# A change to a kernel

A Trainium2 kernel in Tile. Each change is traced through the code before it is run; then its result is given, and at the end why.

## The reference

~~~python
import math
import jax, jax.numpy as jnp
from jax import lax
import numpy as np
D_MODEL = 1024
BATCH = 1
SEQ = 256
DEPTH = 2
CHUNK = 64
N_MIXERS = 2
D_FF = 2816
S5_WIDTH = D_MODEL
S5_GROUP_CH = 16
S5_GROUPS = S5_WIDTH // S5_GROUP_CH
S5_STATE = 64
DT_MIN = 0.001
DT_MAX = 0.1
GMLP_BLOCK = 128
GMLP_WIDTH = D_MODEL
GMLP_HEADS = 8
GMLP_HEAD_CH = GMLP_WIDTH // GMLP_HEADS
DN_ALPHA = (2.0 * DEPTH) ** 0.25
DN_BETA = (8.0 * DEPTH) ** -0.25
LN_EPS = 1e-5
N_S5_LAYERS = (DEPTH + 1) // 2
N_GMLP_LAYERS = DEPTH // 2
kernel_name = "hybrid_s5_gmlp_macaron_deepnorm"
def _layernorm(x, g, b):
    xf = x.astype(jnp.float32)
    mu = jnp.mean(xf, axis=-1, keepdims=True)
    var = jnp.mean(jnp.square(xf - mu), axis=-1, keepdims=True)
    y = (xf - mu) * lax.rsqrt(var + LN_EPS)
    return (y * g.astype(jnp.float32) + b.astype(jnp.float32)).astype(x.dtype)
def _swiglu(x, w_in, w_out):
    gate, up = jnp.split(x @ w_in, 2, axis=-1)
    return (jax.nn.silu(gate) * up) @ w_out
def _complex_linear_combine(earlier, later):
    a1r, a1i, b1r, b1i = earlier
    a2r, a2i, b2r, b2i = later
    ar = a2r * a1r - a2i * a1i
    ai = a2r * a1i + a2i * a1r
    br = a2r * b1r - a2i * b1i + b2r
    bi = a2r * b1i + a2i * b1r + b2i
    return (ar, ai, br, bi)
def _s5_mixer(x, w_in, a_re, a_im, log_dt, b_re, b_im, c_re, c_im, d, w_glu, b_glu, w_out):
    f32 = jnp.float32
    bsz, seq, _ = x.shape
    u = (x @ w_in).astype(f32)
    ug = u.reshape(bsz, seq, S5_GROUPS, S5_GROUP_CH)
    ar = a_re.astype(f32)
    ai = a_im.astype(f32)
    dt = jnp.exp(log_dt.astype(f32))[:, None]
    mag = jnp.exp(ar * dt)
    lam_r = mag * jnp.cos(ai * dt)
    lam_i = mag * jnp.sin(ai * dt)
    den = ar * ar + ai * ai
    coef_r = ((lam_r - 1.0) * ar + lam_i * ai) / den
    coef_i = (lam_i * ar - (lam_r - 1.0) * ai) / den
    br = b_re.astype(f32)
    bi = b_im.astype(f32)
    bbar_r = coef_r[..., None] * br - coef_i[..., None] * bi
    bbar_i = coef_r[..., None] * bi + coef_i[..., None] * br
    bu_r = jnp.einsum('blgc,gpc->lbgp', ug, bbar_r)
    bu_i = jnp.einsum('blgc,gpc->lbgp', ug, bbar_i)
    lam_r_seq = jnp.broadcast_to(lam_r[None, None], (seq, 1, S5_GROUPS, S5_STATE))
    lam_i_seq = jnp.broadcast_to(lam_i[None, None], (seq, 1, S5_GROUPS, S5_STATE))
    _, _, h_r, h_i = lax.associative_scan(
        _complex_linear_combine, (lam_r_seq, lam_i_seq, bu_r, bu_i), axis=0)
    y = (jnp.einsum('lbgp,gcp->blgc', h_r, c_re.astype(f32))
         - jnp.einsum('lbgp,gcp->blgc', h_i, c_im.astype(f32)))
    y = y.reshape(bsz, seq, S5_WIDTH) + d.astype(f32) * u
    y = jax.nn.gelu(y)
    z = y * jax.nn.sigmoid(y @ w_glu.astype(f32) + b_glu.astype(f32))
    return z.astype(x.dtype) @ w_out
def _chunk_causal_block_mask():
    pos = jnp.arange(GMLP_BLOCK)
    return (pos[None, :] // CHUNK) <= (pos[:, None] // CHUNK)
def _gmlp_mixer(x, w_in, b_in, ln_g, ln_b, w_s, b_s, w_out):
    bsz, seq, _ = x.shape
    z = jax.nn.gelu(x @ w_in + b_in)
    u, v = jnp.split(z, 2, axis=-1)
    v = _layernorm(v, ln_g, ln_b)
    v = v.reshape(bsz, seq // GMLP_BLOCK, GMLP_BLOCK, GMLP_HEADS, GMLP_HEAD_CH)
    w = jnp.where(_chunk_causal_block_mask()[None], w_s, jnp.zeros((), w_s.dtype))
    s = jnp.einsum('hij,bnjhc->bnihc', w, v) + jnp.transpose(b_s)[:, :, None]
    gated = u * s.reshape(bsz, seq, GMLP_WIDTH)
    return gated @ w_out
def setup_inputs(seed: int = 0) -> dict:
    key = jax.random.key(seed)
    ks = jax.random.split(key, 32)
    f32 = jnp.float32
    nrm = lambda k, shape, scale: jax.random.normal(k, shape, f32) * scale
    x = jax.random.normal(ks[0], (BATCH, SEQ, D_MODEL), f32)
    ln_g = 1.0 + nrm(ks[1], (DEPTH, 3, D_MODEL), 0.02)
    ln_b = nrm(ks[2], (DEPTH, 3, D_MODEL), 0.02)
    ffn_w_in = nrm(ks[3], (DEPTH, 2, D_MODEL, 2 * D_FF), D_MODEL ** -0.5)
    ffn_w_out = nrm(ks[4], (DEPTH, 2, D_FF, D_MODEL), DN_BETA * D_FF ** -0.5)
    na = N_S5_LAYERS
    s5_w_in = nrm(ks[5], (na, D_MODEL, S5_WIDTH), D_MODEL ** -0.5)
    s5_a_re = -0.5 + nrm(ks[6], (na, S5_GROUPS, S5_STATE), 0.01)
    s5_a_im = (math.pi * jnp.arange(S5_STATE, dtype=f32))[None, None] + nrm(ks[7], (na, S5_GROUPS, S5_STATE), 0.01)
    s5_log_dt = jax.random.uniform(ks[8], (na, S5_GROUPS), f32, math.log(DT_MIN), math.log(DT_MAX))
    s5_b_re = nrm(ks[9], (na, S5_GROUPS, S5_STATE, S5_GROUP_CH), (2.0 * S5_GROUP_CH) ** -0.5)
    s5_b_im = nrm(ks[10], (na, S5_GROUPS, S5_STATE, S5_GROUP_CH), (2.0 * S5_GROUP_CH) ** -0.5)
    s5_c_re = nrm(ks[11], (na, S5_GROUPS, S5_GROUP_CH, S5_STATE), (2.0 * S5_STATE) ** -0.5)
    s5_c_im = nrm(ks[12], (na, S5_GROUPS, S5_GROUP_CH, S5_STATE), (2.0 * S5_STATE) ** -0.5)
    s5_d = nrm(ks[13], (na, S5_WIDTH), 1.0)
    s5_w_glu = nrm(ks[14], (na, S5_WIDTH, S5_WIDTH), S5_WIDTH ** -0.5)
    s5_b_glu = nrm(ks[15], (na, S5_WIDTH), 0.02)
    s5_w_out = nrm(ks[16], (na, S5_WIDTH, D_MODEL), DN_BETA * S5_WIDTH ** -0.5)
    nb = N_GMLP_LAYERS
    g_w_in = nrm(ks[17], (nb, D_MODEL, 2 * GMLP_WIDTH), D_MODEL ** -0.5)
    g_b_in = nrm(ks[18], (nb, 2 * GMLP_WIDTH), 0.02)
    g_ln_g = 1.0 + nrm(ks[19], (nb, GMLP_WIDTH), 0.02)
    g_ln_b = nrm(ks[20], (nb, GMLP_WIDTH), 0.02)
    g_w_s = nrm(ks[21], (nb, GMLP_HEADS, GMLP_BLOCK, GMLP_BLOCK), GMLP_BLOCK ** -0.5)
    g_b_s = 1.0 + nrm(ks[22], (nb, GMLP_HEADS, GMLP_BLOCK), 0.1)
    g_w_out = nrm(ks[23], (nb, GMLP_WIDTH, D_MODEL), DN_BETA * GMLP_WIDTH ** -0.5)
    return {
        "x": x, "ln_g": ln_g, "ln_b": ln_b, "ffn_w_in": ffn_w_in, "ffn_w_out": ffn_w_out,
        "s5_w_in": s5_w_in, "s5_a_re": s5_a_re, "s5_a_im": s5_a_im, "s5_log_dt": s5_log_dt,
        "s5_b_re": s5_b_re, "s5_b_im": s5_b_im, "s5_c_re": s5_c_re, "s5_c_im": s5_c_im,
        "s5_d": s5_d, "s5_w_glu": s5_w_glu, "s5_b_glu": s5_b_glu, "s5_w_out": s5_w_out,
        "g_w_in": g_w_in, "g_b_in": g_b_in, "g_ln_g": g_ln_g, "g_ln_b": g_ln_b,
        "g_w_s": g_w_s, "g_b_s": g_b_s, "g_w_out": g_w_out,
    }
def reference(x, ln_g, ln_b, ffn_w_in, ffn_w_out,
              s5_w_in, s5_a_re, s5_a_im, s5_log_dt, s5_b_re, s5_b_im, s5_c_re, s5_c_im,
              s5_d, s5_w_glu, s5_b_glu, s5_w_out,
              g_w_in, g_b_in, g_ln_g, g_ln_b, g_w_s, g_b_s, g_w_out):
    h = x
    for i in range(DEPTH):
        h = _layernorm(DN_ALPHA * h + 0.5 * _swiglu(h, ffn_w_in[i, 0], ffn_w_out[i, 0]), ln_g[i, 0], ln_b[i, 0])
        j = i // N_MIXERS
        if i % N_MIXERS == 0:
            mix = _s5_mixer(h, s5_w_in[j], s5_a_re[j], s5_a_im[j], s5_log_dt[j], s5_b_re[j], s5_b_im[j],
                            s5_c_re[j], s5_c_im[j], s5_d[j], s5_w_glu[j], s5_b_glu[j], s5_w_out[j])
        else:
            mix = _gmlp_mixer(h, g_w_in[j], g_b_in[j], g_ln_g[j], g_ln_b[j], g_w_s[j], g_b_s[j], g_w_out[j])
        h = _layernorm(DN_ALPHA * h + mix, ln_g[i, 1], ln_b[i, 1])
        h = _layernorm(DN_ALPHA * h + 0.5 * _swiglu(h, ffn_w_in[i, 1], ffn_w_out[i, 1]), ln_g[i, 2], ln_b[i, 2])
    return h
_drawn_inputs = setup_inputs
def setup_inputs(seed=0):
    import zlib
    import numpy as np
    out = dict(_drawn_inputs(seed))
    spreads = {}
    factors = {'s5_a_re': 64.0,
     's5_a_im': 63.552,
     's5_log_dt': 64.0,
     's5_b_re': 64.0,
     's5_b_im': 64.0,
     's5_c_re': 64.0,
     's5_c_im': 64.0,
     's5_b_glu': 37.341,
     'g_b_in': 7.719,
     'g_ln_g': 27.301,
     'g_ln_b': 27.253,
     'g_b_s': 4.431}
    for name, (base, spread) in spreads.items():
        noise = np.random.default_rng([zlib.crc32(name.encode()), seed]).standard_normal(out[name].shape)
        drawn = base * np.exp(spread * noise) if base else spread * noise
        out[name] = __import__('jax').numpy.asarray(drawn.astype(out[name].dtype))
    for name, factor in factors.items():
        out[name] = (out[name] * factor).astype(out[name].dtype)
    return out
~~~

## The kernel

This version passes the check below. Parts that the changes do not touch are left out, as marked.

~~~python
import math
from contextlib import ExitStack
import concourse.bass as bass
import concourse.tile as tile
from concourse import mybir
from concourse.masks import make_identity
from concourse._compat import with_exitstack
F32 = mybir.dt.float32
F32R = mybir.dt.float32r
I32 = mybir.dt.int32
AF = mybir.ActivationFunctionType
ALU = mybir.AluOpType
PSUM = bass.MemoryType.PSUM
P = 128
D = 1024
KD = D // P
SEQ = 256
DFF = 2816
FC = 256
NCH = DFF // FC
ALPHA = math.sqrt(2.0)
EPS = 1e-5
HEADS = 8
PAIRS = 32
CT = 8
T = 4
NS = SEQ // T
TWO_PI = (6.28125, 0.0019350051879882812, 3.019916050561733e-07)
LN2 = (0.693359375, -2.12194440e-4)
ROUND = 1.5 * 2.0 ** 23
SUB = 2048
SUBS = (("ffn", 0, 0), ("s5", 0, 1), ("ffn", 0, 2), ("ffn", 1, 0), ("gmlp", 1, 1), ("ffn", 1, 2))
N_SPLIT = 5
N_RAW = 3
N_Q = 6
N_SMALL = 18
class Stream:
    def __init__(self, nc, raw_pool, split_pool):
        self.nc, self.raw_pool, self.split_pool = nc, raw_pool, split_pool
        self.specs, self.raws, self.parts = [], {}, {}
        self.n_loaded = self.n_split = self.n_done = 0
        self.background = []
        self.limit = None
    def add(self, *parts):
        self.specs.append(parts)
        return len(self.specs) - 1
    def load(self):
        i = self.n_loaded
        raw = self.raw_pool.tile([P, SUB], F32, tag="raw", name=f"raw{i}")
        for dst, src in self.specs[i]:
            self.nc.sync.dma_start(out=dst(raw), in_=src)
        self.raws[i] = raw
        self.n_loaded += 1
    def next_block(self):
        i = self.n_split
        if i == self.n_loaded:
            self.load()
        raw = self.raws.pop(i)
        hi = self.split_pool.tile([P, SUB], F32R, tag="hi", name=f"hi{i}")
        lo = self.split_pool.tile([P, SUB], F32R, tag="lo", name=f"lo{i}")
        self.parts[i] = (hi, lo)
        self.n_split += 1
        return raw, hi, lo
    def split(self, pieces=1, eng=None):
        nc = self.nc
        eng = eng or [nc.vector]
        raw, hi, lo = self.next_block()
        w = SUB // pieces
        for p in range(pieces):
            s = slice(p * w, (p + 1) * w)
            nc.scalar.copy(hi[:, s], raw[:, s])
            eng[p % len(eng)].tensor_tensor(lo[:, s], raw[:, s], hi[:, s].bitcast(F32), op=ALU.subtract)
    def split_slowly(self):
        nc = self.nc
        raw, hi, lo = self.next_block()
        nc.scalar.copy(hi, raw)
        def rest(s):
            nc.vector.tensor_tensor(lo[:, s], raw[:, s], hi[:, s].bitcast(F32), op=ALU.subtract)
        return [lambda s=slice(p, p + SUB // 2): rest(s) for p in (0, SUB // 2)]
    def fill(self):
        end = len(self.specs) if self.limit is None else self.limit
        while self.n_loaded < end and self.n_loaded - self.n_split < N_RAW:
            self.load()
    def tick(self, n=1, pieces=1, eng=None):
        while n and self.n_split < len(self.specs) and self.n_split - self.n_done < N_SPLIT:
            self.split(pieces, eng)
            self.fill()
            n -= 1
        if self.background:
            self.background.pop(0)()
    def get(self, i):
        while self.n_split <= i:
            assert self.n_split - self.n_done < N_SPLIT
            self.tick()
        return self.parts[i]
    def done(self, i):
        self.parts.pop(i)
        self.n_done += 1
@with_exitstack
def hybrid(ctx: ExitStack, tc: tile.TileContext, a: dict, out: bass.AP, subs=SUBS):
    nc = tc.nc
    pool = lambda name, bufs, **kw: ctx.enter_context(tc.tile_pool(name=name, bufs=bufs, **kw))
    const = pool("const", 1)
    raw_p = pool("raw", N_RAW)
    split_p = pool("split", N_SPLIT)
    xt_p = pool("xt", 1)
    g_p = pool("g", 2)
    gt_p = pool("gt", 7)
    ln_p = pool("ln", 1)
    st_p = pool("st", 2)
    mm_p = pool("mm", 4, space=PSUM)
    acc_p = pool("acc", 4, space=PSUM)
    ident = const.tile([P, P], F32, name="ident")
    make_identity(nc, ident)
    zero = const.tile([P, P], F32R, name="zero")
    nc.gpsimd.memset(zero.bitcast(F32), 0.0)
    mhalf = const.tile([P, 1], F32, name="mhalf")
    nc.gpsimd.memset(mhalf, -0.5)
    h = [const.tile([P, D], F32, name=f"h{t}") for t in range(2)]
    xt = xt_p.tile([P, 2, 2, KD, P], F32R, name="xt")
    xth, xtl = ([xt[:, t, j] for t in range(2)] for j in range(2))
    ws = Stream(nc, raw_p, split_p)
    def transpose_split(src, hi, lo, n, perm=False):
        ps = mm_p.tile([P, 512], F32, tag="mm", name="tps")
        for j in range(n):
            nc.tensor.transpose(ps[:, j * P:(j + 1) * P], src[:, j * P:(j + 1) * P], ident)
        v = ps[:, :n * P].rearrange("p (n t) -> p n t", n=n)
        if perm:
            v = v.rearrange("p n (k t) -> p n t k", t=T)
            hi, lo = (x.rearrange("p n (t k) -> p n t k", t=T) for x in (hi, lo))
        nc.scalar.copy(hi, v)
        nc.vector.tensor_tensor(lo, v, hi.bitcast(F32), op=ALU.subtract)
    def make_xt(t, perm=False):
        for g in range(2):
            s = slice(4 * g, 4 * g + 4)
            transpose_split(h[t][:, 512 * g:512 * g + 512], xth[t][:, s], xtl[t][:, s], 4, perm)
    def mm3(ps, xh, xl, wh, wl, start, stop):
        nc.tensor.matmul(ps, xh, wh, start=start, stop=False)
        nc.tensor.matmul(ps, xh, wl, start=False, stop=False)
        nc.tensor.matmul(ps, xl, wh, start=False, stop=stop)
    def mm3t(ps, wh, wl, k, start, stop):
        xh, xl = (xt[:, :, j, k] for j in range(2))
        nc.tensor.matmul(ps, wh, xh, start=start, stop=False)
        nc.tensor.matmul(ps, wh, xl, start=False, stop=False)
        nc.tensor.matmul(ps, wl, xh, start=False, stop=stop)
    def load_ln(li, si, eng):
        g = ln_p.tile([P, D], F32, tag="gam", name="gam")
        b = ln_p.tile([P, D], F32, tag="bet", name="bet")
        eng.dma_start(out=g, in_=a["ln_g"][li, si:si + 1, :].broadcast_to([P, D]))
        eng.dma_start(out=b, in_=a["ln_b"][li, si:si + 1, :].broadcast_to([P, D]))
        return g, b
    def rstd_of(mv, eps):
        rstd = st_p.tile([P, 2], F32, tag="rstd", name="rstd")
        nc.gpsimd.tensor_scalar(rstd[:, 0:1], mv[:, 1:2], eps, 1.0, op0=ALU.add, op1=ALU.mult)
        nc.gpsimd.tensor_tensor(rstd[:, 1:2], rstd[:, 0:1], mhalf, op=ALU.pow)
        return rstd[:, 1:2]
    def normalize(dst, src, mv, rstd, g, b):
        for n in range(2):
            s = slice(512 * n, 512 * n + 512)
            nc.vector.scalar_tensor_tensor(src[:, s], in0=src[:, s], scalar=mv[:, 0:1], in1=g[:, s], op0=ALU.subtract, op1=ALU.mult)
        for n in range(2):
            s = slice(512 * n, 512 * n + 512)
            nc.vector.scalar_tensor_tensor(dst[:, s], in0=src[:, s], scalar=rstd, in1=b[:, s], op0=ALU.mult, op1=ALU.add)
    def layernorm(t, acc, gb, hscale, eps):
        r = ln_p.tile([P, D], F32, tag="r", name="r", bufs=2)
        st = st_p.tile([P, 2, 6], F32, tag="bst", name="bst")
        for n in range(2):
            s = slice(512 * n, 512 * n + 512)
            nc.vector.scalar_tensor_tensor(r[:, s], in0=h[t][:, s], scalar=hscale, in1=acc[n], op0=ALU.mult, op1=ALU.add)
            nc.vector.bn_stats(st[:, n], r[:, s])
        mv = st_p.tile([P, 2], F32, tag="mv", name="mv")
        nc.vector.bn_aggr(mv, st)
        normalize(h[t], r, mv, rstd_of(mv, eps), *gb)
    def add_cols(w, col, width):
        ids = []
        for kh in range(2):
            src = w[512 * kh:512 * kh + 512, col:col + width].rearrange("(k p) n -> p k n", p=P)
            ids.append(ws.add((lambda raw: raw.rearrange("p (k n) -> p k n", k=4), src)))
        return ids
    def add_rows(w, row):
        src = w[row:row + 256, :].rearrange("(k p) n -> p k n", p=P)
        return ws.add((lambda raw: raw.rearrange("p (k n) -> p k n", k=2), src))
    def in_mm(ids, t, ps, ks):
        for k in ks:
            wh, wl = ws.get(ids[k // 4])
            s = slice(512 * (k % 4), 512 * (k % 4) + 512)
            mm3(ps, xth[t][:, k], xtl[t][:, k], wh[:, s], wl[:, s], k == 0, k == KD - 1)
    def done(ids):
        for i in ids:
            ws.done(i)
    def new_acc():
        return [acc_p.tile([P, 512], F32, tag="acc", name="acc") for _ in range(2)]
    def close(li, si, acc, blocks, mm, before, hscale, eps, first, last):
        gb = load_ln(li, si, nc.sync if first else nc.gpsimd)
        for t in range(2):
            for j, b in enumerate(blocks):
                before(t, j)
                for n, kt in [(0, 0), (0, 1), (1, 0), (1, 1)]:
                    mm(j, t, n, kt, acc[t][n])
                if t == 1:
                    ws.done(b)
                    if j == 0:
                        ws.tick()
                elif j < len(blocks) - 1:
                    ws.tick()
            if t == 1 and not last:
                make_xt(0, next_kind[li, si] == "s5")
                ws.tick(1, 2, [nc.gpsimd, nc.vector])
            layernorm(t, acc[t], gb, hscale, eps)
            if last:
                for n in range(2):
                    s = slice(512 * n, 512 * n + 512)
                    (nc.sync, nc.scalar)[n].dma_start(out=out[0, P * t:P * t + P, s], in_=h[t][:, s])
    def plan_ffn(li, fi, fine):
        w_in, w_out = a["ffn_w_in"][li, fi], a["ffn_w_out"][li, fi]
        ids = {"in": {}, "out": {}}
        def add_in(c):
            ids["in"][c] = []
            for kh in range(2):
                parts = []
                step = 2 if fine and c == 0 else 4
                for k in range(0, 4, step):
                    for g in range(2):
                        col = g * DFF + c * FC
                        row = 512 * kh + P * k
                        src = w_in[row:row + P * step, col:col + FC].rearrange("(k p) n -> p k n", p=P)
                        dst = lambda raw, g=g, k=k, step=step: raw.rearrange("p (k g n) -> p k g n", k=4, g=2)[:, k:k + step, g, :]
                        parts.append((dst, src))
                ids["in"][c].append(ws.add(*parts))
        add_in(0)
        add_in(1)
        for c in range(2, NCH):
            add_in(c)
            ids["out"][c - 2] = add_rows(w_out, (c - 2) * FC)
        for c in (NCH - 2, NCH - 1):
            ids["out"][c] = add_rows(w_out, c * FC)
        return ids
    def ffn(ids, li, si, first, last):
        acc = [None, None]
        gts = {}
        pend = []
        def new_gt(c, m):
            if (c, m) not in gts:
                gts[c, m] = gt_p.tile([P, 2, SEQ], F32R, tag="gt", name="gt")
            return gts[c, m]
        def finish_g():
            while pend:
                c, t, g = pend.pop(0)
                ps = mm_p.tile([P, 2, P], F32, tag="mm", name="tps")
                for m in range(2):
                    nc.tensor.transpose(ps[:, m], g[:, m * P:(m + 1) * P], ident)
                for m in range(2):
                    hi, lo = (new_gt(c, m)[:, j, P * t:P * t + P] for j in range(2))
                    nc.scalar.copy(hi, ps[:, m])
                    nc.vector.tensor_tensor(lo, ps[:, m], hi.bitcast(F32), op=ALU.subtract)
        def in_act(c, t, ps):
            sgg = g_p.tile([P, 2, FC], F32, tag="sgg", name="sgg")
            sg, g = sgg[:, 0], sgg[:, 1]
            nc.scalar.activation(sg, ps[:, :FC], AF.Silu)
            nc.vector.tensor_tensor(g, ps[:, FC:], sg, op=ALU.mult)
            pend.append((c, t, g))
        def step_in(c, t):
            ps = mm_p.tile([P, 512], F32, tag="mm", name="ips")
            in_mm(ids["in"][c], t, ps, range(4))
            if t:
                finish_g()
            ws.tick()
            in_mm(ids["in"][c], t, ps, range(4, KD))
            in_act(c, t, ps)
            if t == 1:
                done(ids["in"][c])
            ws.tick()
        def chunk_in(c):
            for m in range(2):
                ps = mm_p.tile([P, 2, SEQ], F32, tag="mm", name="ips")
                for g in range(2):
                    for k in range(KD):
                        wh, wl = ws.get(ids["in"][c][k // 4])
                        s = slice(512 * (k % 4) + FC * g + P * m, 512 * (k % 4) + FC * g + P * m + P)
                        mm3t(ps[:, g], wh[:, s], wl[:, s], k, k == 0, k == KD - 1)
                    if (m, g) == (1, 1):
                        done(ids["in"][c])
                    if g:
                        act_t(c, m, ps)
                    if (m, g) == (0, 1):
                        finish_g()
                    ws.tick()
        def act_t(c, m, ps):
            sgg = g_p.tile([P, 2, SEQ], F32, tag="sgg", name="sgg")
            sg, g = sgg[:, 0], sgg[:, 1]
            x = new_gt(c, m)
            nc.scalar.activation(sg, ps[:, 0], AF.Silu)
            nc.vector.tensor_tensor(g, ps[:, 1], sg, op=ALU.mult)
            nc.scalar.copy(x[:, 0], g)
            nc.vector.tensor_tensor(x[:, 1], g, x[:, 0].bitcast(F32), op=ALU.subtract)
        def start_in():
            i = ids["in"][0]
            ps = [mm_p.tile([P, 512], F32, tag="mm", name="ips") for _ in range(2)]
            make_xt(0)
            ws.tick(1, 4)
            in_mm(i, 0, ps[0], range(4))
            make_xt(1)
            ws.tick(1, 4)
            in_mm(i, 1, ps[1], range(4))
            in_mm(i, 0, ps[0], range(4, KD))
            in_mm(i, 1, ps[1], range(4, KD))
            ws.tick(2)
            for t in range(2):
                in_act(0, t, ps[t])
            done(i)
        def mm_out(c, t, n, kt, ps):
            gh, gl = (gts[c, kt][:, j, P * t:P * t + P] for j in range(2))
            wh, wl = ws.get(ids["out"][c])
            s = slice(D * kt + 512 * n, D * kt + 512 * n + 512)
            mm3(ps, gh, gl, wh[:, s], wl[:, s], c == 0 and kt == 0, c == NCH - 1 and kt == 1)
        def step_out(c, t):
            if c == 0:
                acc[t] = new_acc()
            for kt in range(2):
                for n in range(2):
                    mm_out(c, t, n, kt, acc[t][n])
            if t == 1:
                ws.done(ids["out"][c])
            ws.tick()
        if first:
            start_in()
            chunk_in(1)
        else:
            step_in(0, 0)
            step_in(1, 0)
            make_xt(1)
            step_in(0, 1)
            step_in(1, 1)
        for c in range(2, NCH):
            chunk_in(c)
            if c < NCH - 1:
                step_out(c - 2, 0)
                step_out(c - 2, 1)
        c0 = NCH - 3
        close(li, si, acc, [ids["out"][c] for c in range(c0, NCH)], lambda j, t, n, kt, ps: mm_out(c0 + j, t, n, kt, ps),
              lambda t, j: None, 2 * ALPHA, 4 * EPS, first, last)
    def close_mixer(ids, li, si, before, hscale, eps, first, last):
        def mm(j, t, n, kt, ps):
            wh, wl = ws.get(ids[j])
            k = 2 * j + kt
            s = slice(D * kt + 512 * n, D * kt + 512 * n + 512)
            mm3(ps, xth[t][:, k], xtl[t][:, k], wh[:, s], wl[:, s], k == 0, k == KD - 1)
        close(li, si, [new_acc(), new_acc()], ids, mm, before, hscale, eps, first, last)
    def plan_gmlp():
        cols = [add_cols(a["g_w_in"][0], c, 512) for c in (1024, 1536, 0, 512)]
        return cols, [add_rows(a["g_w_out"][0], 256 * b) for b in range(4)]
    def load_gmlp(pool):
        row = lambda ap: ap.broadcast_to([P, ap.shape[-1]])
        b_v = pool.tile([P, D], F32, name="b_v")
        nc.gpsimd.dma_start(out=b_v, in_=row(a["g_b_in"][0:1, D:2 * D]))
        vg = pool.tile([P, D], F32, name="vg")
        nc.gpsimd.dma_start(out=vg, in_=row(a["g_ln_g"][0:1, :]))
        vb = pool.tile([P, D], F32, name="vb")
        nc.gpsimd.dma_start(out=vb, in_=row(a["g_ln_b"][0:1, :]))
        b_u = load_column(pool, a["g_b_in"][0, 0:D], "b_u")
        b_s = pool.tile([P, HEADS, P], F32, name="b_s")
        nc.gpsimd.dma_start(out=b_s.rearrange("p h i -> p (h i)"), in_=row(a["g_b_s"].rearrange("o h i -> o (h i)")))
        w_s = pool.tile([P, HEADS, P], F32, name="w_s")
        nc.gpsimd.dma_start(out=w_s, in_=a["g_w_s"][0].rearrange("h i j -> i h j"))
        w_st = pool.tile([P, HEADS, P], F32, name="w_st")
        return b_v, vg, vb, b_u, b_s, w_s, w_st
    def prepare_gmlp(par):
        w_s, w_st = par[5:]
        for q in range(2):
            ps = mm_p.tile([P, 512], F32, tag="mm", name="wps")
            for j in range(4):
                nc.tensor.transpose(ps[:, j * P:(j + 1) * P], w_s[:, 4 * q + j], ident)
            nc.scalar.copy(w_st[:, 4 * q:4 * q + 4], ps.rearrange("p (h i) -> p h i", h=4))
        nc.gpsimd.memset(w_st[64:128, :, 0:64], 0.0)
    def gmlp(plan, par, pool, li, si, first, last):
        cols, rows = plan
        b_v, vg, vb, b_u, b_s, _, w_st = par
        v = [pool.tile([P, D], F32, name=f"v{t}") for t in range(2)]
        u = [pool.tile([P, SEQ], F32, name=f"u{h}") for h in range(HEADS)]
        def step_v(c, t):
            ps = mm_p.tile([P, 512], F32, tag="mm", name="zps")
            in_mm(cols[c], t, ps, range(4))
            ws.tick()
            in_mm(cols[c], t, ps, range(4, KD))
            z = v[t][:, 512 * c:512 * c + 512]
            nc.vector.tensor_tensor(z, ps, b_v[:, 512 * c:512 * c + 512], op=ALU.add)
            nc.scalar.activation(z, z, AF.Gelu_apprx_tanh)
            if t == 1:
                done(cols[c])
            ws.tick()
        def step_u(hd):
            ids = cols[2 + hd // 4]
            ps = mm_p.tile([P, SEQ], F32, tag="mm", name="zps")
            for k in range(KD):
                wh, wl = ws.get(ids[k // 4])
                s = slice(512 * (k % 4) + P * (hd % 4), 512 * (k % 4) + P * (hd % 4) + P)
                mm3t(ps, wh[:, s], wl[:, s], k, k == 0, k == KD - 1)
            nc.scalar.activation(u[hd], ps, AF.Gelu_apprx_tanh, bias=b_u[:, hd:hd + 1])
            if hd % 4 == 3:
                done(ids)
            ws.tick()
        def norm_v(t):
            st = st_p.tile([P, 2, 6], F32, tag="bst", name="bst")
            for n in range(2):
                nc.vector.bn_stats(st[:, n], v[t][:, 512 * n:512 * n + 512])
            mv = st_p.tile([P, 2], F32, tag="mv", name="mv")
            nc.vector.bn_aggr(mv, st)
            normalize(v[t], v[t], mv, rstd_of(mv, EPS), vg, vb)
        def spatial(hd):
            ps = mm_p.tile([P, 2, 2, P], F32, tag="mm", name="sps")
            for j in range(2):
                for t in range(2):
                    nc.tensor.matmul(ps[:, j, t], v[t][:, (hd + j) * P:(hd + j + 1) * P], w_st[:, hd + j], start=True, stop=True)
            for j in range(2):
                us = u[hd + j].rearrange("p (t i) -> p t i", t=2)
                x = g_p.tile([P, 2, P], F32, tag="sgg", name="x")
                nc.vector.tensor_tensor(x, ps[:, j], b_s[:, hd + j].unsqueeze(1).broadcast_to([P, 2, P]), op=ALU.add)
                nc.vector.tensor_tensor(us, us, x, op=ALU.mult)
        def split_g(hd):
            us = u[hd].rearrange("p (t i) -> p t i", t=2)
            nc.scalar.copy(xt[:, :, 0, hd], us)
            nc.vector.tensor_tensor(xt[:, :, 1, hd], us, xt[:, :, 0, hd].bitcast(F32), op=ALU.subtract)
        step_v(0, 0)
        step_v(1, 0)
        make_xt(1)
        norm_v(0)
        step_v(0, 1)
        step_v(1, 1)
        norm_v(1)
        for hd in range(HEADS):
            step_u(hd)
            if hd >= 4 and hd % 2:
                spatial(hd - 5)
        spatial(4)
        for hd in range(4):
            split_g(hd)
        spatial(6)
        def before(t, j):
            if t == 0 and j in (1, 2):
                for hd in (2 * j + 2, 2 * j + 3):
                    split_g(hd)
        close_mixer(rows, li, si, before, ALPHA, EPS, first, last)
    def load_column(pool, src, name):
        t = pool.tile([P, CT], F32, name=name)
        with nc.allow_non_contiguous_dma(reason="1024 values, transposed"):
            nc.sync.dma_start(out=t, in_=src.rearrange("(j p) -> p j", p=P))
        return t
    def plan_s5():
        cols = [add_cols(a["s5_w_in"][0], c, 512) for c in (0, 512)]
        glu = [add_rows(a["s5_w_glu"][0], 256 * b) for b in range(4)]
        return cols, glu, [add_rows(a["s5_w_out"][0], 256 * b) for b in range(4)]
    def prepare_s5(sm, qp, dram):
        V, G = nc.vector, nc.gpsimd
        MUL, ADD, SUB = ALU.mult, ALU.add, ALU.subtract
        small = lambda name: sm.tile([P, PAIRS], F32, tag="sm", name=name, bufs=N_SMALL)
        big = lambda name, shape: qp.tile(shape, F32, tag="q", name=name)
        over = lambda x, n: x.unsqueeze(len(x.shape)).broadcast_to([*x.shape, n])
        def tt(e, o, x, y, op):
            e.tensor_tensor(o, x, y, op=op)
            return o
        def ts(e, o, x, s1, op0, s2, op1):
            e.tensor_scalar(o, x, s1, s2, op0=op0, op1=op1)
            return o
        load = nc.sync.dma_start
        m4 = sm.tile([P, PAIRS], F32, name="m4")
        val, zs = {}, []
        res = {"m4": m4, "rows": dram.tile([CT, P, 2, 4, P], F32, name="rows"), "tc": dram.tile([CT, P, D], F32, name="tc")}
        def loads():
            val["raw"] = sm.tile([PAIRS, 2, P], F32, tag="s5t", name="s5a")
            for j, nm in enumerate(("s5_a_re", "s5_a_im")):
                load(out=val["raw"][:, j], in_=a[nm][0].rearrange("(q g) p -> q (g p)", g=2))
            val["ldt"] = small("ldt")
            with nc.allow_non_contiguous_dma(reason="64 values"):
                for g in range(2):
                    src = a["s5_log_dt"].rearrange("o (q g) -> g o q", g=2)[g]
                    load(out=val["ldt"][64 * g:64 * g + 64, :], in_=src.broadcast_to([64, PAIRS]))
            res["d"] = load_column(sm, a["s5_d"][0], "s5d")
            res["bg"] = load_column(sm, a["s5_b_glu"][0], "s5bg")
# ... lines 479 to 497 left out
        def exp_end(name):
            for e in val["e"]:
                V.tensor_scalar(e.bitcast(I32), e.bitcast(I32), 23, None, op0=ALU.logical_shift_left)
                tt(G, val[name], val[name], e, MUL)
        def turn_a():
            ps = mm_p.tile([P, 512], F32, tag="mm", name="aps")
            for j in range(2):
                nc.tensor.transpose(ps[:, PAIRS * j:PAIRS * j + PAIRS], val["raw"][:, j], ident[:PAIRS, :PAIRS])
            for j, nm in enumerate(("ar", "ai")):
                val[nm] = small(nm)
                nc.scalar.copy(val[nm], ps[:, PAIRS * j:PAIRS * j + PAIRS])
            exp(val["ldt"], "dt")
        def angle():
            exp_end("dt")
            th, n, x = tt(G, small("th"), val["ai"], val["dt"], MUL), small("n"), small("x")
            ts(G, n, th, 1.0 / (2.0 * math.pi), MUL, ROUND, ADD)
            ts(G, n, n, -ROUND, ADD, 1.0, MUL)
            for part in TWO_PI:
                ts(G, x, n, -part, MUL, 0.0, ADD)
                tt(G, th, th, x, ADD)
            ts(G, th, th, 3.1415925, ALU.min, -3.1415925, ALU.max)
            val["th"] = th
        def magnitude():
            exp(tt(G, small("adr"), val["ar"], val["dt"], MUL), "mag")
        def sines():
            cs, sn = small("cs"), small("sn")
            nc.scalar.activation(cs, val["th"], AF.Sin, scale=0.5)
            nc.scalar.activation(sn, val["th"], AF.Sin)
            val["cs"], val["sn"] = cs, sn
            exp_end("mag")
# ... lines 528 to 566 left out
        def spread():
            cq = val["fac"][:, T:].rearrange("p a b c -> p (a b c)").rearrange("p (r j s) -> p r j s", r=2, s=4)
            for t in range(T):
                for sq in range(4):
                    G.tensor_copy(cq[32 * t:32 * t + 32, :, :, sq], val["cf"][t][32 * sq:32 * sq + 32])
            val["cq"] = cq
        def seed():
            zc, zn = zs[-1] if zs else (val["cs"], val["sn"])
            oc, os, t1, t2 = small("zc"), small("zs"), small("zt"), small("zu")
            tt(G, t1, zn, zn, MUL)
# ... lines 577 to 587 left out
        def grow(x, level, z):
            L = 1 << level
# ... lines 590 to 592 left out
            if "tmp" not in val:
                val["tmp"] = sm.tile([P, 256], F32, tag="s5t", name="s5t")
# ... lines 595 to 601 left out
        def base_table(level):
            if level == 0:
                val["base"] = ln_p.tile([P, 2, PAIRS, 16], F32, tag="gam", name="base")
                G.memset(val["base"][:, 0, :, 0:1], 1.0)
                G.memset(val["base"][:, 1, :, 0:1], 0.0)
            grow(val["base"], level, zs[level + 1])
        def table(ct, level):
            q = slice(4 * ct, 4 * ct + 4)
            if level == 4:
                val["tb"] = gt_p.tile([P, 2, 4, NS], F32, tag="gt", name="tb")
                for j in range(2):
                    G.tensor_copy(val["tb"][:, j, :, 0:16], val["base"][:, j, q])
            grow(val["tb"], level, [z[:, q] for z in zs[level + 1]])
            if level == 5:
                G.dma_start(out=res["tc"][ct, :, 0:512], in_=val["tb"].rearrange("p j q k -> p (j q k)"))
        def load_b(j):
            nm = ("s5_b_re", "s5_b_im")[j]
            bq = val["bq", j] = qp.tile([P, PAIRS, 4, 16], F32, tag="c", name=f"bq{j}", bufs=2)
            src = a[nm][0].rearrange("(q g) (b p) c -> g b p q c", g=2, b=2)
            for sq in range(4):
                load(out=bq[0:32, :, sq], in_=src[sq // 2, sq % 2])
        def copy_b(j, n):
            nc.scalar.copy(val["bq", j][n:2 * n], val["bq", j][0:n])
        def b_rows(j, part):
            if "s" not in val:
                val["s"] = ln_p.tile([P, 8, 4, 2, 16], F32, tag="bet", name="s")
                V.memset(val["s"], 0.0)
            h = slice(8 * part, 8 * part + 8)
            prod = big("prod", [P, 2, 8, 4, 16])
            for i in range(2):
                tt(V, prod[:, i], val["bq", i][:, h], over(val["cq"][:, i ^ j, h], 16), MUL)
            for g in range(2):
                x = slice(2 * g, 2 * g + 2)
                tt(V, val["s"][:, :, x, g], prod[:, 0, :, x], prod[:, 1, :, x], (SUB, ADD)[j])
        def b_turn(j, part):
            w = big("w", [P, 8, P])
            V.transpose(w.rearrange("p j s -> p (j s)"), val["s"].rearrange("p j s g c -> p (j s g c)"))
            load(out=res["rows"][2 * part:2 * part + 2, :, j].rearrange("t p q s -> p t q s"),
                 in_=w.rearrange("p (t q) s -> p t q s", t=2))
        def b_load():
            b = val["b"] = big("b", [P, 2, PAIRS, 16])
            for j, nm in enumerate(("s5_b_re", "s5_b_im")):
                load(out=b[:, j], in_=a[nm][0].rearrange("(q g) p c -> (g p) q c", g=2))
            val["bar"] = [ln_p.tile([P, PAIRS, 2, 16], F32, tag="r", name=f"bar{j}", bufs=2) for j in range(2)]
            for x in val["bar"]:
                G.memset(x, 0.0)
        def b_bar(j):
            prod = big("prod", [P, 2, PAIRS, 16])
            for i in range(2):
                tt(V, prod[:, i], val["b"][:, i], over(val["cf"][T - 1][:, i ^ j], 16), MUL)
            for g in range(2):
                s = slice(64 * g, 64 * g + 64)
                tt(V, val["bar"][j][s, :, g], prod[s, 0], prod[s, 1], (SUB, ADD)[j])
        def c_load(j):
            cz = val["cz", j] = big(f"cz{j}", [P, PAIRS, 32])
            V.memset(cz, 0.0)
            src = a[("s5_c_re", "s5_c_im")[j]][0].rearrange("(q g) c (b p) -> g b c q p", g=2, b=2)
            for sq in range(4):
                r = 32 * sq + 16 * (sq // 2)
                load(out=cz[r:r + 16], in_=src[sq // 2, sq % 2])
        def c_turn(j):
            x = qp.tile([P, 2, PAIRS, 32], F32, tag="c", name=f"cm{j}", bufs=2)
            val["c", 0, j], val["c", 1, j] = x[:, 0], x[:, 1]
            res["c", j] = x
            V.transpose(x[:, 0].rearrange("p q c -> p (q c)"), val["cz", j].rearrange("p q c -> p (q c)"))
            if j:
                V.tensor_scalar(x[:, 0], x[:, 0], -1.0, None, op0=MUL)
# ... lines 669 to 682 left out
        def k_products(d):
            if d == 0:
                val["k"] = big("k", [P, CT, 3, 32])
                res["k"] = dram.tile([P, CT * 3 * 32], F32, name="kd")
            n = 2 if d == 0 else 1
            ps = mm_p.tile([P, CT, n, 32], F32, tag="mm", name="kps")
# ... lines 689 to 695 left out
            if d:
                nc.gpsimd.dma_start(out=res["k"], in_=val["k"].rearrange("p t d c -> p (t d c)"))
        def call(f, *args):
            return lambda: f(*args)
        none = lambda: None
# ... lines 701 to 718 left out
    def s5(plan, res, qp, li, si, first, last):
        cols, glu, rows = plan
        V, G = nc.vector, nc.gpsimd
        MUL, ADD, SUB = ALU.mult, ALU.add, ALU.subtract
        y = [ln_p.tile([P, 4, SEQ], F32, tag="r", name="y", bufs=2) for _ in range(2)]
        uu = [qp.tile([P, 16, 2, NS // 2], F32, tag="q", name="uu") for _ in range(2)]
        w = [qp.tile([P, 2, 4, P], F32, tag="q", name="w") for _ in range(2)]
        tcs = [qp.tile([P, D], F32, tag="q", name="tc") for _ in range(2)] + [ln_p.tile([P, D], F32, tag="gam", name="tc")]
        buf, pend = {}, []
        def buffers():
            buf["yps"] = [mm_p.tile([P, 512], F32, tag="mm", name="yps")[:, 0:SEQ] for _ in range(2)]
        def early_buffers():
            t = [gt_p.tile([P, 2, 4, NS], F32, tag="gt", name="rot") for _ in range(7)]
            buf.update(p=t[0:2], v=t[2], s=t[3], o=t[4:6], h=t[6],
                       pps=[mm_p.tile([P, 2, 4, NS], F32, tag="mm", name="pps") for _ in range(2)])
        def step(c, t, mid=lambda: None):
            ps = acc_p.tile([P, 512], F32, tag="acc", name="ups")
            in_mm(cols[c], t, ps, range(4))
            mid()
            in_mm(cols[c], t, ps, range(4, KD))
            ut = g_p.tile([P, 512], F32, tag="sgg", name="ut")
            nc.scalar.copy(ut, ps)
            V.transpose(uu[c][:, :, t], ps.rearrange("p (q c) -> p q c", c=32))
            pend.append((c, t, ut))
            if t == 1:
                done(cols[c])
        def turn_u():
            c, t, ut = pend.pop(0)
            ps = acc_p.tile([P, 4, P], F32, tag="acc", name="tu")
            for j in range(4):
                nc.tensor.transpose(ps[:, j], ut[:, P * j:P * j + P], ident)
            dst = y[c].rearrange("p j (t h k) -> p j t h k", t=T, h=2)[:, :, :, t]
            nc.scalar.copy(dst, ps.rearrange("p j (t k) -> p j t k", t=T))
        def load_w(ct):
            nc.sync.dma_start(out=w[ct % 2], in_=res["rows"][ct])
        def load_tc(ct):
            nc.sync.dma_start(out=tcs[ct % 3], in_=res["tc"][ct])
        def inject(ct):
            ps = buf["pps"][ct % 2]
            for j in range(2):
                for q in range(4):
                    rhs = uu[ct // 4][:, 4 * (ct % 4) + q].rearrange("p h k -> p (h k)")
                    nc.tensor.matmul(ps[:, j, q], w[ct % 2][:, j, q], rhs, start=True, stop=True)
        def turned(dst, src, ct):
            tab = tcs[ct % 3][:, 0:512].rearrange("p (j q k) -> p j q k", j=2, q=4)
            for j in range(2):
                V.tensor_tensor(dst[j], src, tab[:, j].unsqueeze(1).broadcast_to([P, 2, 4, NS]), op=MUL)
        def sums(dst, src, ops):
            c, s = src
            for j in range(2):
                x, z = (c[:, 0], s[:, 1]) if j == 0 else (c[:, 1], s[:, 0])
                G.tensor_tensor(dst[:, j], x, z, op=ops[j])
        def scan(ct):
            for j in range(2):
                for q in range(4):
                    f = res["m4"][:, 4 * ct + q:4 * ct + q + 1].broadcast_to([P, NS])
                    V.tensor_tensor_scan(buf["s"][:, j, q], f, buf["v"][:, j, q], 0.0, op0=MUL, op1=ADD)
        def read_out(ct):
# ... lines 777 to 789 left out
            for t in range(T - 1):
                for j in range(2):
                    for q in range(4):
                        c = res["c", j][:, 1, 4 * ct + q] if t == 0 else c2[:, t - 1, j, q]
                        nc.tensor.matmul(ps[qs[q], t, 1:NS], c, x[:, j, q, 0:NS - 1], start=False, stop=t == T - 2 and j == 1,
                                         tile_position=(0, 32 * q))
        def activate(ct):
            yc = y[ct // 4][:, ct % 4]
            V.scalar_tensor_tensor(yc, in0=yc, scalar=res["d"][:, ct:ct + 1], in1=buf["yps"][ct % 2], op0=MUL, op1=ADD)
            nc.scalar.activation(yc, yc, AF.Gelu_apprx_tanh)
            nc.scalar.copy(yx(ct, 0), yc.rearrange("p (t k) -> p t k", t=2))
        def yx(ct, j):
            return xt[:, :, j, ct]
        def split_y(ct):
            yc = y[ct // 4][:, ct % 4]
            G.tensor_tensor(yx(ct, 1), yc.rearrange("p (t k) -> p t k", t=2), yx(ct, 0).bitcast(F32), op=SUB)
        acc = []
        def open_gate():
            for _ in range(4):
                x = acc_p.tile([P, 2, 256], F32, tag="acc", name="gacc")
                nc.tensor.matmul(x.rearrange("p n t -> p (n t)"), zero, zero.unsqueeze(1).broadcast_to([P, 4, P]), start=True, stop=False)
                acc.append(x)
        def gate(ct):
            wh, wl = ws.get(glu[ct // 2])
            yh, yl = (yx(ct, j) for j in range(2))
            for n in range(CT):
                s = slice(D * (ct % 2) + P * n, D * (ct % 2) + P * n + P)
                o = acc[n // 2][:, n % 2]
                nc.tensor.matmul(o, wh[:, s], yh, start=False, stop=False)
                nc.tensor.matmul(o, wh[:, s], yl, start=False, stop=False)
                nc.tensor.matmul(o, wl[:, s], yh, start=False, stop=ct == CT - 1 and n % 2 == 1)
            if ct % 2:
                ws.done(glu[ct // 2])
        def half(n):
            return (buf["p"][0], buf["p"][1], buf["v"], buf["s"])[n // 2][:, n % 2].rearrange("p q k -> p (q k)")
        def tanh(n):
            nc.scalar.activation(half(n), acc[n // 2][:, n % 2], AF.Tanh, bias=res["bg"][:, n:n + 1], scale=0.5)
        def finish(n):
            x = half(n)
            z = buf["o"][n % 2][:, 0].rearrange("p q k -> p (q k)")
            V.scalar_tensor_tensor(z.rearrange("p (k t) -> p t k", t=T), in0=x.rearrange("p (t k) -> p t k", t=T), scalar=1.0,
                                   in1=y[n // 4][:, n % 4].rearrange("p (t k) -> p t k", t=T), op0=ADD, op1=MUL)
            z = z.rearrange("p (t k) -> p t k", t=2)
            nc.scalar.copy(yx(n, 0), z)
            V.tensor_tensor(yx(n, 1), z, yx(n, 0).bitcast(F32), op=SUB)
        ws.limit = glu[-1] + 1
# ... lines 836 to 845 left out
        def start():
            early_buffers()
            inject(0)
            load_w(2)
            turned(buf["p"], buf["pps"][0], 0)
            sums(buf["v"], buf["p"], (ADD, SUB))
            turn_u()
            scan(0)
            turned(buf["o"], buf["s"], 0)
            sums(buf["h"], buf["o"], (SUB, ADD))
        step(1, 1, start)
        kd = ln_p.tile([P, CT, 3, 32], F32, tag="bet", name="kd")
        nc.sync.dma_start(out=kd.rearrange("p t d c -> p (t d c)"), in_=res["k"])
        load_tc(2)
        later = []
        slow = lambda: later.extend(ws.split_slowly())
        rest = lambda: later.pop(0)() if later else None
        slow()
        buffers()
        for i in range(CT + 2):
# ... lines 866 to 888 left out
                activate(i - 1)
                split_y(i - 1)
            rest()
            if i == 1:
                ws.limit = None
            ws.fill()
            if i in (0, 1, 2, 3, 4, 5, 7):
                slow()
        while later:
            rest()
        tanh(0)
        for n in range(CT):
            if n + 1 < CT:
                tanh(n + 1)
            finish(n)
        close_mixer(rows, li, si, lambda t, j: None, 2 * ALPHA, 4 * EPS, first, last)
    next_kind = {x[1:]: y[0] for x, y in zip(subs, subs[1:])}
    with tc.manual_schedule():
        plans = []
        for n, (kind, li, si) in enumerate(subs):
            if kind == "ffn":
                plans.append(plan_ffn(li, si // 2, n == 0))
            elif kind == "gmlp":
                plans.append(plan_gmlp())
            else:
                plans.append(plan_s5())
        nc.sync.dma_start(out=h[0], in_=a["x"][0, 0:P, :])
        ws.load()
        nc.sync.dma_start(out=h[1], in_=a["x"][0, P:2 * P, :])
        ws.fill()
        kinds = [k for k, _, _ in subs]
        if kinds[0] != "ffn":
            make_xt(0, kinds[0] == "s5")
        stack = None
        for n, (kind, li, si) in enumerate(subs):
            first, last = n == 0, n == len(subs) - 1
            nxt = kinds[n + 1] if kind == "ffn" and not last else kind
            if nxt != "ffn":
                if stack is None:
                    stack = ExitStack()
                    if nxt == "gmlp":
                        gm = stack.enter_context(tc.tile_pool(name="gm", bufs=1))
                        par = load_gmlp(gm)
                        ws.background += [lambda: None] * 12 + [lambda: prepare_gmlp(par)]
                    else:
                        sm = stack.enter_context(tc.tile_pool(name="sm", bufs=1))
                        qp = stack.enter_context(tc.tile_pool(name="qp", bufs=N_Q))
                        dr = stack.enter_context(tc.tile_pool(name="dr", bufs=1, space=bass.MemoryType.DRAM))
# ... lines 937 to 941 left out
            if kind == "ffn":
                ffn(plans[n], li, si, first, last)
            elif kind == "gmlp":
                gmlp(plans[n], par, gm, li, si, first, last)
            else:
                s5(plans[n], res, qp, li, si, first, last)
            if kind != "ffn":
                stack.close()
                stack = None
_INS = ["x", "ln_g", "ln_b", "ffn_w_in", "ffn_w_out", "s5_w_in", "s5_a_re", "s5_a_im", "s5_log_dt", "s5_b_re", "s5_b_im",
        "s5_c_re", "s5_c_im", "s5_d", "s5_w_glu", "s5_b_glu", "s5_w_out", "g_w_in", "g_b_in", "g_ln_g", "g_ln_b",
        "g_w_s", "g_b_s", "g_w_out"]
def kernel(**inputs):
# ... lines 955 to 959 left out
    for name in _INS:
        v = _np.ascontiguousarray(inputs[name])
        arrays[f"in_{name}"] = v
        aps[name] = nc.dram_tensor(f"in_{name}", v.shape, mybir.dt.from_np(v.dtype), kind="ExternalInput").ap()
    out = nc.dram_tensor("out_0", (1, SEQ, D), F32, kind="ExternalOutput").ap()
    with tile.TileContext(nc) as tc:
        hybrid(tc, aps, out)
    r = _run(nc, [arrays], core_ids=[0])
    return r.results[0]["out_0"]
~~~

## The check

Each version is built for the chip and then run in the instruction-level simulator with its race detector on. The run must end, and the outputs must be finite and agree with the reference within bounds. A version can fail by a data race, a semaphore race, a deadlock, NaN or inf, wrong values, a read of memory that it has not written, or a refusal by the build. The simulator fills memory that was never written with NaN and refuses most reads of bytes that still belong to an earlier tile. Tile gives a tile its slot at its first write; tiles of one tag take their slots in the order in which the code first writes them, while other ready work may be reordered; a deadlock over slots is found when the kernel is built.

## Change 1, to the kernel above

~~~diff
--- before.py
+++ after.py
@@ -200,7 +200,7 @@
                 if t == 1:
                     ws.done(b)
                     if j == 0:
-                        ws.tick()
+                        ws.tick(1, 2, [nc.gpsimd, nc.vector])
                 elif j < len(blocks) - 1:
                     ws.tick()
             if t == 1 and not last:
@@ -345,7 +345,13 @@
             k = 2 * j + kt
             s = slice(D * kt + 512 * n, D * kt + 512 * n + 512)
             mm3(ps, xth[t][:, k], xtl[t][:, k], wh[:, s], wl[:, s], k == 0, k == KD - 1)
-        close(li, si, [new_acc(), new_acc()], ids, mm, before, hscale, eps, first, last)
+        acc = [new_acc(), new_acc()]
+        for t in range(2):
+            for n, kt in [(0, 0), (0, 1), (1, 0), (1, 1)]:
+                mm(0, t, n, kt, acc[t][n])
+        ws.done(ids[0])
+        ws.tick()
+        close(li, si, acc, ids[1:], lambda j, *args: mm(j + 1, *args), before, hscale, eps, first, last)
     def plan_gmlp():
         cols = [add_cols(a["g_w_in"][0], c, 512) for c in (1024, 1536, 0, 512)]
         return cols, [add_rows(a["g_w_out"][0], 256 * b) for b in range(4)]
@@ -382,12 +388,14 @@
             in_mm(cols[c], t, ps, range(4))
             ws.tick()
             in_mm(cols[c], t, ps, range(4, KD))
+            if t == 1:
+                done(cols[c])
+            ws.tick()
+            return c, t, ps
+        def act_v(c, t, ps):
             z = v[t][:, 512 * c:512 * c + 512]
             nc.vector.tensor_tensor(z, ps, b_v[:, 512 * c:512 * c + 512], op=ALU.add)
             nc.scalar.activation(z, z, AF.Gelu_apprx_tanh)
-            if t == 1:
-                done(cols[c])
-            ws.tick()
         def step_u(hd):
             ids = cols[2 + hd // 4]
             ps = mm_p.tile([P, SEQ], F32, tag="mm", name="zps")
@@ -420,26 +428,21 @@
             us = u[hd].rearrange("p (t i) -> p t i", t=2)
             nc.scalar.copy(xt[:, :, 0, hd], us)
             nc.vector.tensor_tensor(xt[:, :, 1, hd], us, xt[:, :, 0, hd].bitcast(F32), op=ALU.subtract)
-        step_v(0, 0)
-        step_v(1, 0)
+        pend = [step_v(0, 0), step_v(1, 0)]
         make_xt(1)
+        for x in pend:
+            act_v(*x)
         norm_v(0)
-        step_v(0, 1)
-        step_v(1, 1)
+        for c in range(2):
+            act_v(*step_v(c, 1))
         norm_v(1)
         for hd in range(HEADS):
             step_u(hd)
-            if hd >= 4 and hd % 2:
-                spatial(hd - 5)
-        spatial(4)
-        for hd in range(4):
-            split_g(hd)
-        spatial(6)
-        def before(t, j):
-            if t == 0 and j in (1, 2):
-                for hd in (2 * j + 2, 2 * j + 3):
-                    split_g(hd)
-        close_mixer(rows, li, si, before, ALPHA, EPS, first, last)
+            if hd >= 4:
+                spatial(2 * hd - 8)
+                for x in range(2):
+                    split_g(2 * hd - 8 + x)
+        close_mixer(rows, li, si, lambda t, j: None, ALPHA, EPS, first, last)
     def load_column(pool, src, name):
         t = pool.tile([P, CT], F32, name=name)
         with nc.allow_non_contiguous_dma(reason="1024 values, transposed"):
~~~

### Trace

1. The hunks, in order.
- Hunk 1, `close`: the tick after `ws.done(b)` at `t == 1, j == 0` becomes `ws.tick(1, 2, [nc.gpsimd, nc.vector])`. It touches tags raw, hi and lo, and GpSimd now writes one half of a `lo` tile.
- Hunk 2, `close_mixer`: block `ids[0]` is multiplied for both t before `close`, then released, then one tick follows. `close` receives `ids[1:]` with `mm(j + 1, ...)`. It touches the four `acc` banks, `xt[:, :, :, 0:2]` and the stream counters, and it serves both s5 and gmlp.
- Hunk 3, `step_v`: the bias add and Gelu move into `act_v`, and `ps` (tag mm, 4 banks) is returned live.
- Hunk 4, the gmlp body: `make_xt(1)` runs with two zps tiles live. `spatial` and `split_g` move into the `hd` loop at `hd >= 4`, and `before` becomes empty. It touches `xt`, `u`, tags mm and sgg.

2. Hunk 1. Is GpSimd legal here? The added instruction is `tensor_tensor(lo[:, s], raw[:, s], hi[:, s].bitcast(F32), op=ALU.subtract)` with `w = 2048 // 2 = 1024`. Piece 0 goes to GpSimd and piece 1 to VectorE. All three operands come from `raw_p` and `split_p`, which are SBUF. The Trainium skill, "PSUM — Partial Sum Buffer", bars GpSimd only from PSUM operands, so the memory is allowed. `hi[:, 0:1024]` is written by `nc.scalar.copy` on the line above, and `raw` by the DMA in `load`. The two pieces together cover columns 0 to 2047 of `lo`.

3. Hunk 2, accumulation flags. In `mm`, `k = 2 * j + kt`. The prologue runs j = 0, so k = 0 and 1, in the order (n, kt) = (0,0), (0,1), (1,0), (1,1). Each `acc[t][n]` is [128, 512] fp32, one whole bank, and gets `start` at k = 0. `close` then runs j + 1 = 1, 2, 3, so k = 2 to 7, with `stop` at k = 7. Four groups are open at once. Can one clear another's bits? The same skill page says a first matmul clears bits only in the bank of its output, and these are four tiles in a pool of four banks. Each group keeps its sum.

4. Hunk 2, stream counts. `done` is called once for `ids[0]` in the prologue and once each for `ids[1..3]` at t = 1, four in total as before. On entry from gmlp, `done(ids)` at hd = 7 leaves `n_done` at the index of `rows[0]`. `get(rows[j])` then needs at most 4 blocks outstanding before a split, so the assertion `n_split - n_done < N_SPLIT` holds. A tick that splits a fifth block after `ws.done(ids[0])` takes the slot of `rows[0]`, whose matmuls are all written above it. No slot cycle arises there.

5. Hunk 2 under s5. The prologue reads `xth[1][:, 0:2]` earlier than before. `finish(n)` for n = 0 to 7 writes `yx(n, 0)` and `yx(n, 1)`, which are `xt[:, :, j, n]` for both t, and all eight calls precede `close_mixer`. The gacc tiles are last read by `tanh(7)`, also before it. Parts of the s5 body are left out, and nothing is assumed about them.

6. Hunks 3 and 4, mm slots. `step_v(0, 0)` and `step_v(1, 0)` hold two banks, unread until `act_v`. `make_xt(1)` makes two `transpose_split` calls, each with one tps tile. That is 2 + 2 = 4 of 4 slots. Could a fifth tile enter? `ws.tick()` can pop a background job, and `prepare_gmlp` takes wps tiles. It is queued after 12 empty jobs, before the preceding `ffn` call, and that call ticks four times per `chunk_in` over nine chunks, so the job is spent before gmlp starts. Tiles left from the previous `close` have their readers written earlier. The four slots suffice, and both `act_v` calls come before `norm_v(0)`, which reads all of `v[0]`. For t = 1, `act_v(*step_v(c, 1))` fills `v[1]` before `norm_v(1)`.

7. Hunk 4, `spatial` indices. hd = 4, 5, 6, 7 give `spatial(0)`, `spatial(2)`, `spatial(4)`, `spatial(6)`. Each reads `u[x]` and `u[x + 1]`: u0 and u1 at hd = 4, u4 and u5 at hd = 6, u6 and u7 at hd = 7. `step_u(hd)` has written each by then, u7 on the line just above the last call. No unwritten `u` is read.

8. Hunk 4, `split_g` against `step_u`. `split_g(x)` writes `xt[:, :, 0, x]` and `xt[:, :, 1, x]` with the gated `u[x]`. `step_u` calls `mm3t(ps, wh[:, s], wl[:, s], k, ...)` for `k in range(KD)`, and `mm3t` reads `xh, xl = (xt[:, :, j, k] for j in range(2))`. Those reads need the transposed `h` left by `make_xt(0)` and `make_xt(1)`. Does any `split_g` now come before a `step_u`? By hand:
- hd = 0 to 3: `step_u` only, with `xt` intact.
- hd = 4: `step_u(4)` reads an intact `xt`. Then `split_g(0)` and `split_g(1)` overwrite chunks 0 and 1.
- hd = 5: `step_u(5)` reads k = 0 and 1 as gated output and k = 2 to 7 as `h`. Then chunks 2 and 3 are overwritten.
- hd = 6: `step_u(6)` reads four overwritten chunks, k = 0 to 3. Then chunks 4 and 5 go.
- hd = 7: `step_u(7)` reads six overwritten chunks, k = 0 to 5.

In the passing code every `split_g` stood after the whole `hd` loop. No line in the new version restores `xt` between these points. So u5, u6 and u7 are formed from the wrong input.

9. What kind of failure is that? `xt` is one tile in `xt_p`, alive throughout, and its bytes were written under that name, so the read is neither unwritten nor stale. The kernel uses no semaphores of its own, and Tile draws its dependencies from the order of the code: `split_g(0)` waits for the reads of `step_u(4)`, and the matmuls of `step_u(5)` wait for the writes of `split_g(0)`. The accesses are ordered, into the wrong result. The values are finite: a Gelu output times a spatial sum, where `g_ln_g` is scaled by about 27, passes through one more matmul and a Gelu, which stays far inside fp32 range. Heads 5, 6 and 7 are 384 of 1024 columns of `gated`. They feed k = 5 to 7 of the output projection for all 256 rows, and the layernorms after it keep the result finite but different.

10. Removed block. The `before` hook issued `split_g(4..7)` during `close`. These now run at hd = 6 and 7, so all eight chunks are written before the prologue in `close_mixer` reads k = 0. No needed wait leaves with the hook.

11. Weighing. Steps 2 to 7 and 10 closed: legal operands, separate banks, matching stream counts, four mm slots for four tiles. Step 8 did not close, and it follows from the order of the code on every schedule. A build refusal or slot deadlock would come earlier, but none was found in the printed lines. The forecast is that the kernel builds, runs to the end without a race, and gives finite outputs that miss the reference by a wide margin, because `step_u(5)`, `step_u(6)` and `step_u(7)` read `xt` after `split_g` has replaced it.

Verdict before the run: it gives wrong values (chance of passing: 2 in 100).

### Result

The version gave wrong values.

~~~text
output 0 (1, 256, 1024): relative error 1.293e+00 (under 2e-2 is asked for); farthest at (0, 34, 774): 2.8453927040100098 for -3.2398018836975098
~~~

## Trying a fix

Step 8 found this fault. The finite relative error of 1.293e+00, farthest at (0, 34, 774), fits `step_u(5)`, `step_u(6)` and `step_u(7)` reading two, four and six chunks of `xt` that `split_g` had replaced. Every `split_g` must follow `step_u(7)`; the `spatial` calls may stay.

~~~diff
--- before.py
+++ after.py
@@ -441,6 +441,6 @@
             if hd >= 4:
                 spatial(2 * hd - 8)
-                for x in range(2):
-                    split_g(2 * hd - 8 + x)
+        for hd in range(HEADS):
+            split_g(hd)
         close_mixer(rows, li, si, lambda t, j: None, ALPHA, EPS, first, last)
     def load_column(pool, src, name):
~~~

All eight `step_u` calls now read the transposed `h`, and all eight chunks hold gated output before the prologue of `close_mixer` reads k = 0. The patch adds no tile and moves no stream call. `spatial` touches only `u`, `v`, `w_st`, `b_s` and its own mm and sgg tiles. What is left is a second fault in the new prologue or in the GpSimd half of `lo`, which the wrong values could have hidden; steps 2 to 6 make that unlikely. Chance of passing: 94 in 100.

The patched version passed the check.

The run confirms that with every `split_g` after the `hd` loop the outputs agree with the reference (not run on a chip). The patch cures the fault, but gives up the interleaving of `split_g` with `step_u`; the `spatial` calls and the other hunks stay, none tested alone. "Every `split_g` must follow `step_u(7)`" holds only while `split_g` writes `xt`; a separate destination that `close_mixer` reads would also mend it.

## Why change 1 failed

A buffer may be overwritten only after the last read that needs its old contents. The rule comes from the code: `split_g` writes into the same `xt` that `mm3t` reads over all eight k for each `step_u`. Before the change every `split_g` call stood after the whole `hd` loop, and that order alone protected the transposed `h`. The order of the code makes the error, so a chip would compute wrong values too (not run).

The trace in hindsight. Step 8 decided it, and its hand run of hd = 4 to 7 recounts correctly. Step 9 undercounts in one place: it has the gated values pass through one more matmul and Gelu, but `split_g(5)` at hd = 6 writes the already wrong u5 into chunk 5, which `step_u(7)` reads, so some values pass through two. The build accepted GpSimd's write to the `lo` half (step 2), a call the original `close` already makes after `make_xt(0, ...)`, and the four mm slots of step 6. The run reported wrong values, not NaN or inf, as step 9 estimated without arithmetic. The patched version passed with the tick of step 2, the prologue of steps 3 and 4, the `pend` and `make_xt(1)` lines of step 6, the `spatial` calls of step 7 and the empty `before` of step 10 all in place. Step 5 said that parts of the s5 body are left out, and it assumed nothing about them. Step 6 counted the background queue without the left-out lines before the `ffn` call.

To carry over. When a write into a shared operand tile such as `xt` moves into a loop, list for each trip which chunks are already overwritten and which later matmuls of that loop still need the old contents. Ordered accesses raise no race, and the result can be finite but wrong.
